# A change to a kernel

A Trainium2 kernel in Tile. Each change is traced through the code before it is run; then its result is given, and at the end why.

## The inputs

From the reference program:

~~~python
D_MODEL = 1024
BATCH = 1
SEQ = 512
DEPTH = 2
N_A_LAYERS = DEPTH // 2
N_B_LAYERS = DEPTH - N_A_LAYERS
LRU_WIDTH = D_MODEL * 3 // 2
LRU_BLOCKS = 16
LRU_BLOCK_W = LRU_WIDTH // LRU_BLOCKS
CONV_WIDTH = 4
LRU_C = 8.0
N_Q_HEADS = 16
N_KV_HEADS = 2
GROUP = N_Q_HEADS // N_KV_HEADS
HEAD_DIM = 64
ATT_WIDTH = N_Q_HEADS * HEAD_DIM
WINDOW = 128
BLOCK = 128
EPS = 1e-6
DEPTH_2 = 1
H_NSA = 4
H_DIL = 6
H_SB = 6
DIL_PAIRS = ((128, 1), (512, 4), (2048, 16))
N_DIL_GROUPS = len(DIL_PAIRS)
H_PER_DIL = H_DIL // N_DIL_GROUPS
CMP_LEN = 32
CMP_STRIDE = 16
CMP_HIDDEN = 128
SEL_BLOCK = 64
SEL_TOPK = 16
WIN_NSA = 512
Q_BLOCK = 128
D_FF = 4 * D_MODEL
N_SOFTMAX_HEADS = H_NSA + H_DIL
RMS_EPS = 1e-6
NEG_INF = -1e30
FORCE_BONUS = 1e4
NSA_Q_W = H_NSA * HEAD_DIM
NSA_KV_W = 6 * HEAD_DIM
NSA_GATE_W = 3 * H_NSA
DIL_W = 3 * H_DIL * HEAD_DIM
SB_W = 3 * H_SB * HEAD_DIM
D_PROJ = NSA_Q_W + NSA_KV_W + NSA_GATE_W + DIL_W + SB_W
D_CAT = (H_NSA + H_PER_DIL + H_SB) * HEAD_DIM
def setup_inputs(seed=0):
    out = dict(first_inputs(seed))
    for name, value in second_inputs(seed + 1).items():
        if name != "x":
            out[name + "_2"] = value
    return out
def setup_inputs(seed=0):
    import zlib
    import numpy as np
    out = dict(_drawn_inputs(seed))
    spreads = {}
    factors = {'a_norm_g': 4.885,
     'a_gate_r_b': 8.0,
     'a_gate_i_b': 8.0,
     'kv_norm_g': 8.0,
     'k_norm_g': 8.0,
     'b_norm_g': 8.0,
     'q_norm_g': 8.0,
     'sinks': 27.627,
     'norm_mix_2': 18.774,
     'norm_mlp_2': 27.88,
     'qk_gain_nsa_2': 40.587,
     'qk_gain_dil_2': 53.004,
     'cmp_pe_2': 24.816}
    for name, (base, spread) in spreads.items():
        noise = np.random.default_rng([zlib.crc32(name.encode()), seed]).standard_normal(out[name].shape)
        drawn = base * np.exp(spread * noise) if base else spread * noise
        out[name] = jnp.asarray(drawn.astype(out[name].dtype))
    for name, factor in factors.items():
        out[name] = (out[name] * factor).astype(out[name].dtype)
    return out
~~~

## The kernel

This version passes the check below. Parts that the changes do not touch are left out, as marked.

~~~python
from contextlib import ExitStack
from itertools import cycle
import numpy as np
import concourse.bass as bass
import concourse.tile as tile
from concourse import mybir
F32 = mybir.dt.float32
F32R = mybir.dt.float32r
I32 = mybir.dt.int32
AF = mybir.ActivationFunctionType
OP = mybir.AluOpType
AX = mybir.AxisListType
P = 128
S = 512
D = 1024
KT = D // P
NB = S // P
# ... lines 18 to 22 left out
SL_DIL = SL_2[:6]
SL_NSA = SL_2[6:]
LN2_HI = 0.693359375
LN2_LO = -2.12194440e-4
ORDER = mybir.DependencyInfo(mybir.DependencyClass.NoSync, mybir.DependencyReason.DATA)
# ... lines 28 to 42 stand in the diff
        pool = lambda name, bufs: ctx.enter_context(tc.tile_pool(name=name, bufs=bufs))
        self.const = pool("const", 1)
        self.xp = pool("xres", 1)
        self.xh = pool("xhl", 2)
        self.wr = pool("wraw", 2)
        self.ws = pool("wsplit", WB)
# ... lines 49 to 54 stand in the diff
        self.tp = ph.enter_context(self.tc.tile_pool(name=name, bufs=1))
        self.roles(**roles)
        return ph
    def roles(self, **roles):
# ... lines 59 to 66 stand in the diff
        if name in ("cms", "cry", "crt"):
            return self.sm.tile([P, 8], F32, name=name, tag=name, bufs=1)[:, :n]
        if name[:2] in ("ms", "hr", "nr", "nv"):
            return self.sm.tile([P, 32], F32, name=name, tag="sd", bufs=6)[:, :n]
        w = 8 if n <= 8 else 32
        return self.sm.tile([P, w], F32, name=name, tag=f"s{w}", bufs=30 if w == 8 else 4)[:, :n]
    def tmp(self, shape, tag, bufs, dt=F32, name=None):
        return self.tp.tile(shape, dt, name=name or tag, tag=tag, bufs=bufs)
# ... lines 75 to 82 left out
    def split(self, hi, lo, src, pool=False):
        self.nc.scalar.activation(hi, src, AF.Copy)
        self.low(lo, src, hi, pool)
# ... lines 86 to 98 left out
    def wchunk(self, src, n, kper, per, gains=None):
        nc = self.nc
        raw = self.wr.tile([P, 1024], F32, name="raw", tag="raw")
        nc.sync.dma_start(raw[:, :kper * n], src)
        out = []
        for k0 in range(0, kper, per):
            ks = range(k0, min(k0 + per, kper))
            m = len(ks) * n
            hi = self.ws.tile([P, 512], F32R, name="whi", tag="whi")[:, :m]
            lo = self.ws.tile([P, 512], F32R, name="wlo", tag="wlo")[:, :m]
            src_ = raw[:, k0 * n:k0 * n + m]
            nc.scalar.activation(hi, src_, AF.Copy)
            self.low(lo, src_, hi, self.pool_low)
            out.append((ks, hi.rearrange("p (k n) -> p k n", n=n), lo.rearrange("p (k n) -> p k n", n=n)))
        return out
    def linear(self, src, kt, n, xs, token_major, banks, kper=2):
        nc = self.nc
        nb = NB if token_major else n // P
        for c in range(kt // kper):
            for ks, hi, lo in self.wchunk(src[c], n, kper, 2 if n <= 256 else 1):
                for b in range(nb):
                    if c == 0 and ks[0] == 0:
                        banks.append(self.ps("d"))
# ... lines 122 to 136 left out
    def linear2(self, src, xs, outs, cls=False):
        nc = self.nc
        banks = []
        for c in range(2):
            for ks, hi, lo in self.wchunk(src[c], 256, 4, 2):
                for b in range(NB):
                    if c == 0 and ks[0] == 0 and b % 2 == 0:
                        banks.append(self.ps("d"))
                    out = banks[b // 2][:, b % 2 * 256:b % 2 * 256 + 256]
                    t = slice(b, None, NB) if cls else slice(b * P, (b + 1) * P)
                    for j in range(2):
                        k = 4 * c + ks[j]
                        xhi, xlo = xs(k)
                        for i, (a_, b_) in enumerate(((xhi, hi), (xhi, lo), (xlo, hi))):
# ... lines 151 to 159 left out
    def run(self, *gens):
        for _ in self.mix(*gens):
            pass
    def mix(self, *gens):
        live = [list(g) + [0.0] if isinstance(g, tuple) else [g, 1.0, 0.0] for g in gens]
        while live:
            for item in list(live):
                item[2] += item[1]
                while item[2] >= 1.0 - 1e-9:
                    item[2] -= 1.0
                    try:
                        next(item[0])
                    except StopIteration:
                        live.remove(item)
                        break
            yield
    def setup(self):
        nc, d, const = self.nc, self.d, self.const
        t = lambda name, shape, dt=F32: const.tile(shape, dt, name=name)
        self.x = [self.xp.tile([P, S], F32, name=f"x{k}") for k in range(KT)]
# ... lines 180 to 191 left out
        ps = self.ps("d")
# ... lines 193 to 206 left out
                self.x2[k // 4] = self.xh.tile([P, 4, 2, S], F32R, name="xhl", tag="xhl")
# ... lines 208 to 218 left out
    def stats(self, bank, sq_tile, rows=True, cls=False):
        nc = self.nc
        acc = []
# ... lines 222 to 231 left out
        ps = self.ps(bank)
# ... lines 233 to 295 left out
    def layer_a(self):
        nc, d = self.nc, self.d
        self.pool_low = False
        with self.phase("a", d="012345", t="67"):
# ... lines 300 to 305 left out
            st = {}
            def branch(g):
# ... lines 308 to 315 left out
                xc, xh = [], []
                for j in range(3):
# ... lines 318 to 323 left out
                    for i in range(3):
                        o = 3 - i
                        nc.vector.scalar_tensor_tensor(c[:, o:], xn[:, :S - o], cw(i), c[:, o:], OP.mult, OP.add)
                    s = self.tmp([P, 2, S], "xcs", 6, F32R)
                    self.split(s[:, 0], s[:, 1], c, True)
                    xc.append(c)
                    xh.append(s)
                st[g] = [xc, xh]
            def gate(g):
                gt = []
                yield from self.linear(d["a_w_in"][2 * g + 1], KT, 384, self.xs, False, gt)
                out = []
                for j in range(3):
# ... lines 337 to 341 left out
                    out.append(gg)
                st[g].append(out)
            def recur(g):
                xc, xh, gates = st[g]
                pairs = [(0, 0), (1, 0), (0, 1), (1, 1), (2, 1), (1, 2), (2, 2)]
                w = [[(hi[:, i], lo[:, i]) for ks, hi, lo in self.wchunk(d["a_bd"][r, g], P, 7, 4) for i in range(len(ks))] for r in range(2)]
                b3 = lambda name: self.tmp([P, 3, S], name, 1)
                la, a3, v3 = b3("la"), b3("a3"), b3("v3")
                for j in range(3):
                    ch = 3 * g + j
                    for r in range(2):
                        ps = self.ps("d")
                        ks = [(i, k) for i, (k, jj) in enumerate(pairs) if jj == j]
                        for n_, (i, k) in enumerate(ks):
                            hi, lo = w[r][i]
                            nc.tensor.matmul(ps, lhsT=hi, rhs=xh[k][:, 0], start=n_ == 0, stop=False)
                            nc.tensor.matmul(ps, lhsT=hi, rhs=xh[k][:, 1], start=False, stop=False)
                            nc.tensor.matmul(ps, lhsT=lo, rhs=xh[k][:, 0], start=False, stop=n_ == len(ks) - 1)
# ... lines 360 to 371 left out
                if g == 3:
                    y.append(self.xh.tile([P, 4, 2, S], F32R, name="y3", tag="xhl"))
                for j in range(3):
# ... lines 375 to 378 left out
                    self.split(y[g][:, j, 0], y[g][:, j, 1], hs, g < 3)
            self.run(branch(0))
            self.run(gate(0))
            self.lam_const()
            for g in range(1, 4):
                self.run(branch(g))
                recur(g - 1)
                self.run(gate(g))
            recur(3)
            ys = lambda k: (y[k // 3][:, k % 3, 0], y[k // 3][:, k % 3, 1])
            self.roles(d="67012345")
            for m in range(2):
# ... lines 391 to 393 left out
                self.run(self.linear(d["a_w_out"][m], 12, 512, ys, False, out), (self.early(4 * m), 0.25))
                self.add_residual(out, 4 * m)
    def head_norm(self, raws, heads, fac=None, off=0):
# ... lines 397 to 404 left out
        wide_ = lambda c: c[:, off:off + NB].unsqueeze(2).to_broadcast([P, NB, heads])
# ... lines 406 to 410 left out
        if fac is not None:
            nc.vector.tensor_tensor(v3(y), v3(y), fac.unsqueeze(1).to_broadcast([P, NB, heads]), OP.mult)
        for t in range(NB):
            r = raws[t][:, :n].rearrange("p (h e) -> p h e", h=heads)
            nc.vector.tensor_tensor(r, r, y[:, t * heads:(t + 1) * heads].unsqueeze(2).to_broadcast([P, heads, 64]), OP.mult)
    def urgent(self):
        return self.tc.high_priority(HI)
    def take(self, banks, n):
        out = []
        with self.urgent():
            for t in range(NB):
                r = self.tmp([P, 256], "raw", self.raws) if n <= 256 else self.nat()
                self.evac(r[:, :n], banks[t][:, :n])
                out.append(r)
        return out
    def flip_in(self, src, n, role="t"):
        ps = self.ps(role)
# ... lines 428 to 430 left out
    def stack(self, src, heads, dst, ts):
        src = src.rearrange("p (h e) -> p h e", h=heads)
        for h0 in range(0, heads, 4):
            s = self.tmp([P, 4, 2, 64], self.stk, self.stks, F32R, "stk")
            self.split(s[:, :, 0], s[:, :, 1], src[:, h0:h0 + 4], True)
# ... lines 436 to 439 left out
    def double(self, src, heads, dst, ts):
        nc = self.nc
        s = self.tmp([P, heads, 2, 2, 64], self.stk, self.stks, F32R, "stk")
        v = src.unsqueeze(2).to_broadcast([P, heads, 2, 64])
        self.split(s[:, :, 0], s[:, :, 1], v)
        yield
        ps = self.flip_in(lambda i: s[:, i // 2, i % 2].rearrange("p u e -> p (u e)").bitcast(F32), 2 * heads)
# ... lines 447 to 450 left out
        nc.vector.tensor_tensor_reduce(p, sc, tab, slope, BIG, OP.add, OP.min, neg)
        nc.scalar.activation(p, p, AF.Exp, bias=neg, scale=-1.0, accum_out=den)
    def acc(self, group, out, lhsT, rhs, last=False):
        mm = self.nc.tensor.matmul(out, lhsT=lhsT, rhs=rhs, start=not group, stop=last)
        for m in group if last else group[:1]:
# ... lines 456 to 462 stand in the diff
        hi, lo = self.tmp([P, 512], "pt", 4, F32R, "pth"), self.tmp([P, 512], "pt", 4, F32R, "ptl")
        self.split(hi[:, :n], lo[:, :n], ps[:, :n])
        return hi, lo
    def vsplit(self, dst, src, heads, scale):
        v = src.rearrange("p (h e) -> p h e", h=heads)
        self.nc.scalar.activation(dst[:, :, 0:64], v, AF.Copy, scale=scale)
        self.nc.vector.scalar_tensor_tensor(dst[:, :, 64:128], v, scale, dst[:, :, 0:64].bitcast(F32), OP.mult, OP.subtract)
    def fold(self, out, o, n, j):
        if n == 512:
            for c in (0, 256):
                self.fold(out[:, c:c + 256], o[:, c:c + 256], 256, j)
            return
        a_, b_ = slice(64 * j, 64 * j + 64), slice(64 - 64 * j, 128 - 64 * j)
        t = self.tmp([P, 256], "fold", 2)
        tv = t if len(o.shape) == 2 else t.rearrange("p (a q) -> p a q", a=o.shape[1])
        ov = out if len(o.shape) == 2 else out.rearrange("p (a q) -> p a q", a=o.shape[1])
        self.nc.scalar.activation(tv[a_], o[b_], AF.Copy)
        self.nc.vector.tensor_tensor(ov[a_], o[a_], tv[a_], OP.add)
    def pipeline(self, units):
        depth = max(len(u) for u in units)
        for i in range(len(units) + depth - 1):
            for j in range(depth):
                if 0 <= i - j < len(units) and j < len(units[i - j]):
                    units[i - j][j]()
            yield
    @staticmethod
    def idle(n):
        for _ in range(n):
            yield
    @staticmethod
    def seq(*gs):
        for g in gs:
            yield from g
    def layer_b(self):
        nc, d = self.nc, self.d
        self.pool_low, self.nats, self.pbs, self.stks, self.raws, self.pw, self.stk = True, 1, 5, 3, 8, 528, "stk"
        with self.phase("b", d="01", s="234", t="5", o="67"):
# ... lines 500 to 504 left out
            def consts():
                yield from self.idle(3)
# ... lines 507 to 509 left out
                yield from self.idle(6)
                nc.vector.tensor_scalar(nsink, self.rows[:, 512:528], -1.0, None, OP.mult)
                nc.vector.tensor_tensor(gqk, self.rows[:, 0:64], self.rows[:, 64:128], OP.mult)
                yield from self.idle(5)
                nc.vector.tensor_scalar(self.rb, self.rb, 0.5, None, OP.mult)
            vx = one("vx", [P, NB, 2, P], F32R)
            kt = one("kt", [P, 2, 2, S], F32R)
            big = lambda name: self.tmp([P, 4, 2, S], "big", 3, F32R, name)
            q, y, gate = {}, {}, {}
            ready, late = set(), {}
            def q_chunk(c, half):
                banks = []
                yield from self.linear2(d["b_w_q"][2 * c + half], self.xs, banks)
# ... lines 523 to 529 left out
                for t in range(NB):
                    yield from self.stack(raws[t], 4, q[c][:, 4 * half:4 * half + 4], slice(t * P, (t + 1) * P))
            def kv_chunk():
                banks = []
                x2, done = [big("xk0"), big("xk1")], {}
                def xk(k):
                    t = x2[k // 4]
                    if k not in done:
                        done[k] = t[:, k % 4, 0], t[:, k % 4, 1]
                        g = self.gains[:, 1, k:k + 1]
                        nc.scalar.activation(done[k][0], self.x[k], AF.Copy, scale=g)
                        nc.vector.scalar_tensor_tensor(done[k][1], self.x[k], g, done[k][0].bitcast(F32), OP.mult, OP.subtract)
                    return done[k]
                yield from self.linear2(d["w_kv"], xk, banks)
# ... lines 544 to 546 left out
                done.clear()
# ... lines 548 to 552 left out
                for t in range(NB):
                    r = raws[t][:, :P].rearrange("p (h e) -> p h e", h=2)
                    nc.vector.tensor_tensor(r, r, gqk.unsqueeze(1).to_broadcast([P, 2, 64]), OP.mult)
                    yield from self.double(r, 2, kt, slice(t * P, (t + 1) * P))
            def g_chunk(c, half):
                banks = []
                yield from self.linear(d["b_w_g"][2 * c + half], KT, 256, self.xs, False, banks, kper=4)
                for j in range(2):
                    hp = 2 * half + j
                    g = gate[c, hp] = self.tmp([P, S], "gate", 4)
# ... lines 563 to 567 left out
                    if (c, hp) in late:
                        late.pop((c, hp))()
                    yield
            def attend(c):
                y[c] = big("y")
                units = []
                for hp in range(4):
                    ctx = {}
                    for b in range(NB):
                        units.append(unit(c, hp, b, ctx))
                yield from self.pipeline(units)
            def unit(c, hp, b, ctx):
                nk = 2 if b else 1
                n = nk * P
                u = {}
                def s1():
                    sc = self.ps("s")
                    p = u["p"] = self.ptile().rearrange("p (j n) -> p j n", j=2)
# ... lines 586 to 588 left out
                    for j in range(2):
                        h = 2 * hp + j
                        out = sc[:, j * 256:j * 256 + n]
                        for i in range(2):
                            nc.tensor.matmul(out, lhsT=q[c][:, h, b * P:(b + 1) * P],
                                             rhs=kt[:, c, i, (b + 1 - nk) * P:(b + 1) * P], start=i == 0, stop=i == 1)
# ... lines 595 to 602 left out
                def s1b():
                    p, den = u["p"], u["den"]
                    nc.vector.reciprocal(den, den)
                    if c == 1 and (hp, b) >= POOL_FROM:
                        nc.gpsimd.tensor_tensor(p[:, :, :n], p[:, :, :n], den.unsqueeze(2).to_broadcast([P, 2, n]), OP.mult)
# ... lines 608 to 610 left out
                def s2():
                    u["pt"] = self.turned2([u["p"][:, j, i * P:(i + 1) * P] for i in range(nk) for j in range(2)])
                def s3():
# ... lines 614 to 617 left out
                    for i in range(nk):
# ... lines 619 to 639 left out
            ys = lambda k: (y[k // 4][:, k % 4, 0], y[k // 4][:, k % 4, 1])
# ... lines 641 to 658 left out
        self.roles(d=order)
# ... lines 660 to 662 left out
    def head(gen, n):
        for _ in range(n):
            try:
                next(gen)
            except StopIteration:
                return
            yield
    def mixers(self):
        nc, d = self.nc, self.d
        self.pool_low, self.nats, self.pbs, self.stks, self.raws, self.pw, self.stk = True, 3, PB, 3, RW, 512, "nat"
        with self.phase("c", d="01", s="234", t="5", o="67"):
# ... lines 674 to 687 left out
            vc = t("vc", [P, P])
            tk, vst, cat = {}, {}, {}
# ... lines 690 to 781 left out
            def dil_chunk(g, name, gains, fac, off):
# ... lines 783 to 790 left out
                for b in range(NB):
                    if gains:
                        v = raws[b][:, 256 - 64 * gains:].rearrange("p (h e) -> p h e", e=64)
                        nc.vector.tensor_tensor(v, v, gk[:, 3].unsqueeze(1).to_broadcast([P, gains, 64]), OP.mult)
                    ps = self.flip_in(lambda i: raws[b][:, i * P:(i + 1) * P], 2)
                    ts = slice(b * P, (b + 1) * P)
                    self.split(dst[:, :, 0, ts], dst[:, :, 1, ts], ps[:, :256].rearrange("p (i t) -> p i t", i=2))
                    yield
            def scores(out, q, k, rows, qs, ks):
                for i, (a_, b_) in enumerate(((0, 0), (0, 1), (1, 0))):
                    nc.tensor.matmul(out, lhsT=q[rows, a_, qs], rhs=k[rows, b_, ks], start=i == 0, stop=i == 2)
            def stick(p):
                ctx = {}
                return [stick_unit(p, j, bp, ctx) for j in range(2) for bp in range(2)]
            def stick_unit(pr, j, bp, ctx):
                rows = slice(64 * j, 64 * j + 64)
                u = {"p": [], "pt": []}
                def s1(k):
                    def f():
# ... lines 810 to 812 left out
                        qk = tk["s", pr]
                        scores(sc[:, :n], qk[:, 0], qk[:, 1], rows, slice(b * P, n), slice(0, n))
                        beta, fail = self.ptile(), self.ptile()
# ... lines 816 to 821 left out
                        u["p"].append(beta)
                    return f
                def s2():
                    blk = lambda k, i: u["p"][k][:, i * P:(i + 1) * P]
                    for i0 in range(0, 2 * bp + 2, 2):
                        ii = [i for i in (i0, i0 + 1) if i <= 2 * bp + 1]
                        u["pt"].append(self.turned2([blk(k, i) for i in ii for k in range(2) if k or i <= 2 * bp]))
                def s3():
                    if bp == 0:
                        ctx["o", j], ctx["g", j] = self.ps("o"), []
                    o, group = ctx["o", j], ctx["g", j]
                    c0 = 256 * bp
                    for i in range(2 * bp + 2):
# ... lines 835 to 837 left out
                        for e in range(2):
                            self.acc(group, out, vst[pr][:, i, j], pt[e][:, at:at + w], bp == 1 and i == 3 and e == 1)
                    if bp == 1:
                        if j == 0:
                            ctx["y"] = self.tmp([P, S], "y", YB)
                        self.fold(ctx["y"], o, 512, j)
                        if j == 1:
                            tk["y", pr] = ctx["y"]
                return [s1(0), s1(1), s2, s3]
            def compress():
                for c in range(2):
                    ww = self.ptile()[:, :512].rearrange("p (l n) -> p l n", n=32)
# ... lines 850 to 852 left out
                    for i in range(2):
                        nc.vector.tensor_tensor(ww[:, 8 * i:8 * i + 8, :31], wv[:, 0::2, i:i + 31],
                                                pe[:, c, 8 * i:8 * i + 8].unsqueeze(2).to_broadcast([P, 8, 31]), OP.add)
                    self.split(wx[:, :, 0], wx[:, :, 1], ww)
                    yield
                    hid = self.ps("k")
                    for part in range(4):
                        raw1 = self.nat()
                        both = c4("w1", [P, 4, 2, P], tag="cat")
                        nc.sync.dma_start(raw1, d["cmp_w1"][c, part])
                        r1 = raw1.rearrange("p (l n) -> p l n", n=P)
                        self.split(both[:, :, 0], both[:, :, 1], r1, True)
# ... lines 865 to 882 left out
                    nc.vector.tensor_scalar(h4, u.unsqueeze(1).to_broadcast([P, 4, 32]), 0.5, None, OP.mult)
                    ps = self.ps("k")
                    nc.tensor.matmul(ps[:, 0:64], lhsT=h4.rearrange("p a n -> p (a n)"), rhs=w2[:, c], start=True, stop=True)
                    if c == 1:
                        nc.vector.tensor_copy(vc[:, 0:64], ps[:, 0:64])
# ... lines 888 to 899 left out
                    self.split(s[0], s[1], kn.unsqueeze(1).to_broadcast([P, 2, 64]), True)
# ... lines 901 to 903 left out
            def cmp_unit(b):
                u = {}
                b4 = lambda v: v.unsqueeze(2).to_broadcast([P, 4, 32])
                def s1():
                    sc = self.ps("s")
                    for h in range(4):
                        for i in range(2):
                            nc.tensor.matmul(sc[:, 32 * h:32 * h + 32], lhsT=tk["nq"][:, h, b * P:(b + 1) * P], rhs=kc[:, i],
                                             start=i == 0, stop=i == 1)
                    s = u["s"] = tiny([P, 4, 32])
                    ng, dn, cf = self.small(4, "cng"), self.small(4, "cdn"), self.small(4, "ccf")
                    nc.vector.tensor_tensor(s, sc[:, :P].rearrange("p (h n) -> p h n", h=4),
                                            ctab[:, b].unsqueeze(1).to_broadcast([P, 4, 32]), OP.add)
                    nc.vector.tensor_tensor(s, s, b4(self.fac[:, 28:32]), OP.mult)
                    nc.vector.tensor_reduce(ng, s, AX.X, OP.min)
                    nc.vector.tensor_scalar(ng, ng, 1e29, None, OP.min)
                    nc.vector.tensor_tensor(s, s, b4(ng), OP.subtract)
                    nc.scalar.activation(s, s, AF.Exp, scale=-1.0)
                    nc.vector.tensor_reduce(dn, s, AX.X, OP.add)
                    nc.vector.tensor_scalar(dn, dn, 1e-30, None, OP.max)
                    nc.vector.reciprocal(cf, dn)
                    nc.vector.tensor_tensor(cf, cf, g12[:, b].rearrange("p (h c) -> p h c", h=4)[:, :, 0], OP.mult)
# ... lines 926 to 932 stand in the diff
                ctx = {}
                return [nsa_unit(pr, b, r, ctx) for b in range(NB) for r in range(2)]
            def nsa_unit(pr, b, r, ctx):
                n = (b + 1) * P
                u = {"p": [], "pt": []}
                def s1():
                    den, neg = self.small(2, "den"), self.small(2, "neg")
                    scs = [self.ps("s") for _ in range(2)]
                    for j in range(2):
                        for i in range(2):
                            nc.tensor.matmul(scs[j][:, :n], lhsT=tk["nq"][:, 2 * pr + j, b * P:n], rhs=tk["nk"][:, r, i, :n],
                                             start=i == 0, stop=i == 1)
                    for j in range(2):
                        p = self.ptile()
                        self.softmax(p[:, :n], scs[j][:, :n], cons[:, 512 - n:512], SL_NSA[2 * pr + j], neg[:, j:j + 1], den[:, j:j + 1])
                        u["p"].append(p)
                    u["den"] = den
                def s2():
# ... lines 951 to 954 left out
                    for j in range(2):
                        p = u["p"][j]
                        nc.gpsimd.tensor_tensor(p[:, :n], p[:, :n], den[:, j:j + 1].to_broadcast([P, n]), OP.mult)
                def s3():
                    for i0 in range(0, b + 1, 2):
                        u["pt"].append(self.turned2([u["p"][j][:, i * P:(i + 1) * P] for i in range(i0, min(i0 + 2, b + 1)) for j in range(2)]))
                def s4():
                    if r == 0 and b % 2 == 0:
                        ctx["o"], ctx["g"] = self.ps("o"), []
                    o, group = ctx["o"], ctx["g"]
                    out = o[:, (b % 2) * 256:(b % 2) * 256 + 256]
                    for i in range(b + 1):
                        at = i % 2 * 256
                        for e in range(2):
# ... lines 969 to 975 stand in the diff
                        ctx["y"] = self.tmp([P, S], "y", YB)
                    ov = o.rearrange("p (b j q) -> p b j q", b=2, j=2)
                    half = ctx["y"][:, (b // 2) * 256:(b // 2) * 256 + 256]
                    for j in range(2):
                        self.fold(half, ov[:, :, j], 256, j)
                    if b == NB - 1:
                        cat[pr] = c4("cat", [P, 2, S], tag="cat")
                        self.split(cat[pr][:, 0], cat[pr][:, 1], ctx["y"], True)
                return [s1, s2, s3, s4]
            def dil_head(h, ctx):
                rows = slice(64 * h, 64 * h + 64)
                p0, p12 = [], []
                st = {}
                def near(bp):
                    def f():
                        if bp == 0:
# ... lines 992 to 998 stand in the diff
                            scores(sc[:, 256 * k:256 * k + n], tk["dn"][:, 0], tk["dn"][:, 1], rows, slice(b * P, (b + 1) * P),
                                   slice((b + 1) * P - n, (b + 1) * P))
                        for k in range(2):
                            b = 2 * bp + k
                            n = min(b + 1, 2) * P
                            self.softmax(p[:, 256 * k:256 * k + n], sc[:, 256 * k:256 * k + n], cons[:, 768 - n:768],
                                         SL_DIL[h], st["n0"][:, b:b + 1], st["d0"][:, b:b + 1])
                        p0.append(p)
                    return f
# ... lines 1008 to 1014 stand in the diff
                        for c in range(4):
                            s = slice(c * P, (c + 1) * P)
                            at = slice(4 * g + c, 4 * g + c + 1)
                            self.softmax(p[:, s], sc[:, s], cons[:, 768 + P * g:896 + P * g], SL_DIL[2 + 2 * g + h],
                                         st["n1"][:, at], st["d1"][:, at])
                        p12.append(p)
                    return f
                def merge():
                    v = nc.vector
                    g2 = lambda a: a.rearrange("p (g c) -> p g c", g=2)
                    over = lambda a: a.unsqueeze(1).to_broadcast([P, 2, 4])
                    n1, d1, n0, d0 = st["n1"], st["d1"], st["n0"], st["d0"]
# ... lines 1027 to 1030 left out
                    v.tensor_tensor(d1, d1, w1, OP.mult)
                    v.tensor_tensor(d1[:, 0:4], d1[:, 0:4], d1[:, 4:8], OP.add)
                    ex = self.small(32, "ex").rearrange("p (c s b) -> p c s b", c=4, s=2)
                    per = lambda a: a.unsqueeze(2).to_broadcast([P, 4, 4])
                    sel = bsel.unsqueeze(1).to_broadcast([P, 4, 4])
                    v.tensor_tensor(ex[:, :, 0], per(m1), sel, OP.mult)
                    v.tensor_tensor(ex[:, :, 1], per(d1[:, 0:4]), sel, OP.mult)
# ... lines 1038 to 1048 left out
                    v.tensor_tensor(d0, d0, w0[:, 0:4], OP.mult)
                    v.tensor_tensor(tt, cv[:, 4:8], w0[:, 4:8], OP.mult)
                    v.tensor_tensor(tt, tt, d0, OP.add)
# ... lines 1052 to 1061 left out
                    st["w0"], st["w1"] = w0, w1
                def scale():
                    for bp in range(2):
                        a = P if bp == 0 else 0
                        if bp == 0:
                            nc.vector.tensor_scalar(p0[0][:, 0:P], p0[0][:, 0:P], st["w0"][:, 0:1], None, OP.mult)
                            nc.vector.tensor_scalar(p0[0][:, 256:512], p0[0][:, 256:512], st["w0"][:, 1:2], None, OP.mult)
                        else:
                            v = p0[1][:, :512].rearrange("p (b n) -> p b n", b=2)
                            nc.vector.tensor_tensor(v, v, st["w0"][:, 2:4].unsqueeze(2).to_broadcast([P, 2, 256]), OP.mult)
                    for g in range(2):
                        v = p12[g][:, :512].rearrange("p (c n) -> p c n", c=4)
                        eng = nc.gpsimd if g else nc.vector
                        eng.tensor_tensor(v, v, st["w1"][:, 4 * g:4 * g + 4].unsqueeze(2).to_broadcast([P, 4, P]), OP.mult)
# ... lines 1076 to 1079 left out
                def pv0(half):
                    def f():
# ... lines 1082 to 1087 left out
                        for k in range(2):
                            i = half + 2 * k
                            w = 256 if i < 3 else P
                            for e in range(2):
                                self.acc(ctx["g"], ctx["o"][:, i * P:i * P + w], vst["d0"][:, i, h], pt[e][:, 256 * k:256 * k + w],
# ... lines 1093 to 1095 left out
                        if h == 0:
                            ctx["y"] = self.tmp([P, S], "y", YB)
# ... lines 1098 to 1100 left out
                def pv12(g):
                    def f():
                        pt = self.turned2([p12[g][:, c * P:(c + 1) * P] for c in range(4)])
                        for c in range(4):
                            for e in range(2):
                                self.acc(ctx["g"], ctx["o"][:, c * P:(c + 1) * P], vst["d1" if g == 0 else "d2"][:, c, h],
                                         pt[e][:, c * P:(c + 1) * P], g == 1 and c == 3 and e == 1)
                        if g == 1:
                            o = ctx["o"].rearrange("p (c n) -> p n c", c=4)
                            y = ctx["y"].rearrange("p (n c) -> p n c", c=4)
                            t = self.tmp([P, S], "y", YB).rearrange("p (n c) -> p n c", c=4)
# ... lines 1112 to 1115 left out
                            if h == 1:
                                tk["y", 3] = ctx["y"]
                    return f
                return [near(0), near(1), far(0), far(1)], [merge, scale], [pv0(0), pv0(1), pv12(0), pv12(1)]
            def dil():
                pk = self.tmp([P, 1032], "wct", 1, name="pick")
                pick[:] = [pk[:, :512], pk[:, 512:1024]]
                for i in range(2):
                    nc.sync.dma_start(pick[i], d["pick"][i])
                ctx = {}
                a_, b_ = dil_head(0, ctx), dil_head(1, ctx)
                for f in a_[0] + a_[1]:
                    f()
                    yield
                for f, g in zip(a_[2], b_[0]):
                    f()
                    g()
                    yield
                for f in b_[1] + b_[2]:
                    f()
                    yield
            pick = []
            nsa_q, nsa_k, raw, cmp = q_chunk(), k_chunk(), raw_chunk(), compress()
# ... lines 1139 to 1173 stand in the diff
            for j in range(4):
                if j == 2:
                    self.prep(self.gains[:, 4])
                self.run(self.out_part(d["w_out_2"][j][2:3], 2, lambda k: ys(4 + k), j), (self.early(4) if j > 1 else self.idle(0), 1.0))
    def out_part(self, src, kt, xs, j):
        banks = []
        yield from self.linear(src, kt, 256, xs, False, banks)
        self.add_residual(banks, 2 * j)
        yield
    def mlp(self):
# ... lines 1184 to 1186 left out
        with self.phase("m", d="0123", t="7", e="4567"):
            t = lambda name, bufs: self.tmp([P, S], name, bufs)
# ... lines 1189 to 1192 left out
            def up(g):
                banks = []
                yield from self.linear(d["w_up"][g], KT, 512, self.xs, False, banks)
# ... lines 1196 to 1205 left out
            def down(c):
                w = [[self.tmp([P, 2, S], "wd", WD) for _ in range(2)] for _ in range(4)]
# ... lines 1208 to 1224 left out
                for n, (s, m, fs, fm) in enumerate(steps):
                    bank = [self.ps("e") for _ in range(2)]
                    ops = []
                    for p in range(4):
# ... lines 1229 to 1233 left out
                        self.split(sh, sl, s[p], p in POOL_S[c])
                        wh, wl = (self.ws.tile([P, 512], F32R, name=n_, tag=n_) for n_ in ("whi", "wlo"))
                        self.split(wh, wl, m[p], p in POOL_D[c])
                        ops.append(((sh, wh), (sh, wl), (sl, wh)))
# ... lines 1238 to 1248 left out
            def product(bank, ops, p, i):
                for k, (x_, y_) in enumerate(ops[0]):
                    nc.tensor.matmul(bank, lhsT=x_[:, i * P:(i + 1) * P], rhs=y_, start=p == 0 and k == 0, stop=p == 3 and k == 2)
            def collect(c, n, i, bank, s):
# ... lines 1253 to 1259 left out
                def finish(acc, part, tok, col, more=None):
                    r = r2[:, 2 * tok + i:2 * tok + i + 1]
                    v(acc, acc, part, OP.add)
                    nc.vector.scalar_tensor_tensor(acc, acc, r, turned(2 * tok + i, col), OP.mult, OP.add)
                    if more is not None:
                        nc.vector.scalar_tensor_tensor(acc, more, r, acc, OP.mult, OP.add)
                    nc.sync.dma_start(d["out"][2 * tok + i][:, col], acc)
# ... lines 1267 to 1281 left out
            self.run(up(0), stats)
            nc.vector.tensor_tensor(r2, self.rstd[:, :NB], self.rstd[:, :NB], OP.mult)
            self.roles(d="4567")
            self.run(up(1))
            self.roles(d="0123")
            for c in range(4):
                dn = down(c)
                if c < 3:
                    self.run(up(2 * c + 2))
                self.run(self.head(dn, 20))
                if c < 3:
                    self.run(up(2 * c + 3))
                self.run(dn)
# ... lines 1295 to 1309 left out
def arrange(i):
# ... lines 1311 to 1340 left out
    kv, gt, dl, st = 256, 640, 652, 1804
    h = lambda j: r(kv + 64 * j, kv + 64 * j + 64)
    dil = lambda j: r(dl + P * j, dl + P * j + P)
# ... lines 1344 to 1397 left out
~~~

## The check

Each version is built for the chip and then run in the instruction-level simulator with its race detector on. The run must end, and the outputs must be finite and agree with the reference within bounds. A version can fail by a data race, a semaphore race, a deadlock, NaN or inf, wrong values, a read of memory that it has not written, or a refusal by the build. The simulator fills memory that was never written with NaN and refuses most reads of bytes that still belong to an earlier tile. Tile gives a tile its slot at its first write; tiles of one tag take their slots in the order in which the code first writes them, while other ready work may be reordered; a deadlock over slots is found when the kernel is built.

## Change 1, to the kernel above

~~~diff
--- before.py
+++ after.py
@@ -28,15 +28,16 @@
 HI = 0
 POOL_FROM = (0, 0)
 YS = 4
-DP = 5
-PT = 3
+PQ = (4, 4)
+Q = [0.5, 0.5, 1.0, 0.3]
+ORDER_C = ["nq", "nk", "ss1", "svs", "d0", "dvs", "d1", "d2", "ss2", "out1"]
 RL, HB, WD, ZB, SP_ = 3, 14, 8, 8, 12
 POOL_S = [(), (), (), (0, 1, 2, 3)]
 POOL_D = [(1, 3), (1, 3), (1, 3), (1, 3)]
 NI = 0
 WB = 6
-A8, C4, RW, PB, YB = 4, 4, 4, 6, 3
-R = [1.0, 6.0, 0.713, 4.0, 4.0, 6.0, 4.0, 2.0, 2.4, 4.0, 2.0, 1.0]
+A8, C4, RW, PB, YB = 4, 5, 5, 6, 3
+R = [1.0, 6.0, 0.713, 4.0, 4.0, 6.0, 4.0, 2.0, 2.4, 4.0, 2.0, 4.0]
 class Program:
     def __init__(self, ctx, tc, d):
         self.ctx, self.tc, self.nc, self.d = ctx, tc, tc.nc, d
@@ -49,6 +50,7 @@
         self.sm = pool("small", 40)
         self.psum = ctx.enter_context(tc.tile_pool(name="psum", bufs=1, space=bass.MemoryType.PSUM))
         self.flip = 0
+        self.q = ""
         self.role = {}
     def phase(self, name, **roles):
         ph = ExitStack()
@@ -59,8 +61,10 @@
         for k, v in roles.items():
             self.role[k] = self.role[v] if v in self.role else cycle(v)
     def ps(self, role):
+        if role in "so":
+            role += self.q
         tag = "b" + next(self.role[role])
-        return self.psum.tile([P, 512], F32, name="ps_" + role, tag=tag, bufs=1)
+        return self.psum.tile([P, 512], F32, name="ps_" + role[0], tag=tag, bufs=1)
     def small(self, n, name="c"):
         if name in ("nry", "r64", "rh"):
             return self.sm.tile([P, 8], F32, name=name, tag=name, bufs=2)[:, :n]
@@ -456,7 +460,7 @@
             self.tc.add_manual_dep(mm.ins, m.name, ORDER, reason="one group per bank")
         group.append(mm.ins)
     def ptile(self):
-        return self.tmp([P, self.pw], "p", self.pbs)
+        return self.tmp([P, self.pw], "p" + self.q, self.pbs if not self.q else PQ[int(self.q) - 1])
     def turned2(self, blocks):
         n = len(blocks) * P
         ps = self.flip_in(lambda i: blocks[i], len(blocks), "s")
@@ -926,7 +930,7 @@
                     nc.vector.tensor_tensor(s, s, b4(cf), OP.mult)
                 def s2():
                     ps = self.flip_in(lambda i: u["s"].rearrange("p h n -> p (h n)"), 1, "s")
-                    nc.vector.tensor_tensor(ct[:, b], ps[:, :P].unsqueeze(1).to_broadcast([P, 2, P]),
+                    nc.vector.tensor_tensor(ct[0][:, b], ps[:, :P].unsqueeze(1).to_broadcast([P, 2, P]),
                                             hsel.unsqueeze(2).to_broadcast([P, 2, P]), OP.mult)
                 return [s1, s2]
             def nsa(pr):
@@ -969,7 +973,7 @@
                             self.acc(group, out, vst["n"][:, i, r], u["pt"][i // 2][e][:, at:at + 256])
                     if r == 1:
                         g = slice(64 * pr, 64 * pr + 64)
-                        self.acc(group, out, vc[g, :], ct[g, b].rearrange("p j q -> p (j q)"), b % 2 == 1)
+                        self.acc(group, out, vc[g, :], ct[0][g, b].rearrange("p j q -> p (j q)"), b % 2 == 1)
                     if b % 2 == 0 or r == 0:
                         return
                     if b == 1:
@@ -992,7 +996,7 @@
                             st["n0"], st["d0"] = self.small(4, "n0"), self.small(4, "d0")
                             st["n1"], st["d1"] = self.small(8, "n1"), self.small(8, "d1")
                         sc = self.ps("s")
-                        p = self.tmp([P, 512], "dp", DP)
+                        p = self.ptile()
                         for k in range(2):
                             b = 2 * bp + k
                             n = min(b + 1, 2) * P
@@ -1008,7 +1012,7 @@
                 def far(g):
                     def f():
                         sc = self.ps("s")
-                        p = self.tmp([P, 512], "dp", DP)
+                        p = self.ptile()
                         for c in range(4):
                             s = slice(c * P, (c + 1) * P)
                             scores(sc[:, s], tk["dq"][:, g], tk["dk"][:, g], rows, s, s)
@@ -1139,35 +1143,65 @@
             svs, dvs = v_chunk(5, stick_v), v_chunk(6, dil_v, 4)
             ds = [dil_chunk(2, "dn", 2, self.fac[:, 20:24], 0), dil_chunk(3, "dq", 0, self.fac[:, 24:28], 4), dil_chunk(4, "dk", 4, None, 4)]
             ss = [stick_chunk(p) for p in range(3)]
-            h = lambda g: self.head(g, 16)
+            self.q = "1"
             self.run(self.head(ss[0], 8), self.stats("t", lambda: self.ptile()[:, :S], cls=True), consts())
+            self.q = ""
             self.roles(d="2346")
             self.run(self.head(raw, 32), ss[0])
             next(raw)
-            self.roles(d="01", o="6", k="7")
-            att = self.pipeline(stick(0))
-            self.run(self.seq(h(nsa_q), h(nsa_k), self.head(ss[1], 8)),
-                     (att, R[4]), (self.seq(raw, self.mix(cmp, self.seq(nsa_q, nsa_k))), R[5]))
-            self.run(att)
-            self.roles(o="67")
-            ct = self.tmp([P, 1032], "wct", 1, name="ct")[:, :1024].rearrange("p (b j q) -> p b j q", b=NB, j=2)
-            un = nsa(0)
-            att = self.pipeline(un[:2] + [cmp_unit(b) for b in range(NB)] + un[2:] + nsa(1))
-            self.run(self.seq(h(svs), h(ds[0]), h(ds[1])),
-                     (self.seq(raw, self.mix(cmp, self.seq(nsa_q, nsa_k)), self.mix((att, R[6]), self.seq(ss[1], svs, ds[0]))), R[7]))
-            self.run(att)
-            att = self.pipeline(stick(1))
-            self.run(self.seq(h(ds[2]), h(dvs), self.head(ss[2], 8)), (self.mix((att, R[8]), self.seq(svs, ds[0], ds[1], ds[2], dvs, ss[2])), R[9]))
-            self.run(att)
-            late = self.xh.tile([P, 4, 2, S], F32R, name="late", tag="xhl")
-            parts = lambda k: cat[k] if k < 2 else late[:, k - 2]
+            self.roles(d="01", s1="23", o1="6", s2="4", o2="7", t="5", k="6")
+            done = {"ss0"}
+            ct = []
+            def nsa_all():
+                self.roles(s1="23")
+                ct.append(self.tmp([P, 1032], "wct", 1, name="ct")[:, :1024].rearrange("p (b j q) -> p b j q", b=NB, j=2))
+                un = nsa(0)
+                return self.pipeline(un[:2] + [cmp_unit(b) for b in range(NB)] + un[2:] + nsa(1))
+            late = []
+            parts = lambda k: cat[k] if k < 2 else late[0][:, k - 2]
             ys = lambda k: (parts(k)[:, 0], parts(k)[:, 1])
-            put = lambda i, k: self.split(late[:, i, 0], late[:, i, 1], tk["y", k], True)
-            att = self.mix(self.seq(ds[2], dvs, dil()), (self.seq(ss[2], self.pipeline(stick(2))), R[11]))
-            put(0, 0)
-            put(1, 1)
-            self.run(self.seq(*(self.out_part(d["w_out_2"][j][0:2], 4, ys, j) for j in range(4))), (att, R[10]))
-            self.run(att)
+            put = lambda i, k: self.split(late[0][:, i, 0], late[0][:, i, 1], tk["y", k], True)
+            def out1():
+                late.append(self.xh.tile([P, 4, 2, S], F32R, name="late", tag="xhl"))
+                put(0, 0)
+                put(1, 1)
+                for j in range(4):
+                    yield from self.out_part(d["w_out_2"][j][0:2], 4, ys, j)
+            gens = {"nq": (nsa_q, 16), "nk": (nsa_k, 16), "ss1": (ss[1], 8), "ss2": (ss[2], 8), "svs": (svs, 16), "dvs": (dvs, 16),
+                    "d0": (ds[0], 16), "d1": (ds[1], 16), "d2": (ds[2], 16), "out1": (out1(), 99)}
+            need = {"out1": {"nsa", "st0", "st1"}}
+            dense = [(n,) + gens[n] for n in ORDER_C]
+            tails = [("raw", raw)]
+            queues = [("", tails, Q[0]), ("1", [("cmp", lambda: cmp, {"raw"})], Q[1]),
+                      ("1", [("nsa", nsa_all, {"nq", "nk", "cmp"}), ("dil", dil, {"raw", "d0", "d1", "d2", "dvs"})], Q[2]),
+                      ("2", [(f"st{p}", (lambda p: lambda: self.pipeline(stick(p)))(p), {f"ss{p}"} | ({"svs"} if p else set())) for p in range(3)], Q[3])]
+            credit = [0.0] * 4
+            live = [None] * 4
+            while dense or any(q[1] for q in queues) or any(live):
+                if dense and need.get(dense[0][0], set()) <= done:
+                    name, gen, n = dense[0]
+                    self.q = ""
+                    alive = next(gen, "end") != "end"
+                    dense[0] = (name, gen, n - 1)
+                    if not alive or n == 1:
+                        dense.pop(0)
+                        if alive:
+                            tails.append((name, gen))
+                for i, (q, items, rate) in enumerate(queues):
+                    if live[i] is None and items and (len(items[0]) == 2 or items[0][2] <= done):
+                        it = items.pop(0)
+                        self.q = q
+                        live[i] = (it[0], it[1] if len(it) == 2 else it[1]())
+                    if live[i] is None:
+                        continue
+                    credit[i] += rate
+                    while credit[i] >= 1 and live[i]:
+                        credit[i] -= 1
+                        self.q = q
+                        if next(live[i][1], "end") == "end":
+                            done.add(live[i][0])
+                            live[i] = None
+            self.q = ""
             put(2, 2)
             put(3, 3)
             self.roles(d="01234567")
~~~

### Trace

1. The hunks, in order.
 - Constants: `DP` and `PT` go. `PQ = (4, 4)`, `Q` and `ORDER_C` arrive. `C4` and `RW` go from 4 to 5, and `R[11]` changes.
 - `self.q = ""` is new state.
 - `ps`: role "s" or "o" gets the suffix `self.q`, which picks PSUM bank tags.
 - `ptile`: the tag becomes "p" + q, with `PQ[int(q) - 1]` slots when q is set.
 - `ct` becomes a one-element list in `cmp_unit` and `nsa_unit`.
 - `dil_head`: tag "dp" (5 slots) becomes `self.ptile()`.
 - The schedule of `mixers` becomes a loop over one dense stream and four queues, with banks `d="01", s1="23", o1="6", s2="4", o2="7", t="5", k="6"`.

2. Are all role names defined before use? The first run sets `self.q = "1"`, but the printed part uses `self.stats("t", ...)` and a chunk head, and `linear` takes role "d". `role in "so"` is false for "d", "t" and "k". Later "s1", "o1", "s2" and "o2" are set before the loop, and q "" still has "s" and "o" from `self.phase("c", ...)`. No printed line asks for a missing key.

3. Does the Python loop end? `done` gains a name when its queue entry ends.
 - "raw" opens `tails`; dense entries are appended to that same list.
 - `out1` needs nsa, st0 and st1, and is last in `ORDER_C`, so it blocks no chunk.
 - It ends before 99 steps, is popped without entering `done`, and nobody waits for it.
 - dil needs raw, d0, d1, d2 and dvs, which all come from the tails.
 - A chunk that ended inside its head would never enter `done`. The chunk bodies are left out, so that stays open but unsupported.

4. `ct` and "wct". `ct.append(...)` runs when `nsa_all()` is called, before any `cmp_unit` step. `ct[0][:, b]` is written by s2 of the cmp units. The reads are in `nsa_unit` s4 at r == 1. The first is un[1], b = 0: un[1] is at position 1, so its s4 is at iteration 4. cmp b=0 is at position 2, so its s2 is at iteration 3, written before. For b = 3 all cmp units are long past. `pk` uses the same tag in `dil`, which follows nsa in the same queue. Both close on the queue order.

5. Space. "dp" at 5 × 2 KiB goes. "p" at 6 × 2 KiB becomes p1 and p2 at 4 × 2 KiB each, if nothing takes a ptile under q "". One more "cat" slot adds 4 KiB if `C4` counts it, and one more "raw" slot adds 1 KiB. The total cannot be formed, and known growth is small.

6. The "pt" tag (4 slots) is shared by queues 1 and 2. `nsa_unit` s3 for b = 3 makes 2 `turned2` calls, so 4 tiles, within one step. Stick s2 for bp = 1 also makes 4 within one step. Each step's tiles are contiguous in code order, and their readers use only o banks. A later step waits for earlier readers that do not depend on it. No cycle arises from this tag alone.

7. The "p1" tag in the nsa pipeline. Slots: PQ[0] = 4. `nsa_unit` s1 calls `self.ptile()` twice. The last read of those tiles is in s3: `self.turned2([u["p"][j][:, ...]])`. `pipeline` emits, at iteration i, s1(u_i), s2(u_{i-1}), s3(u_{i-2}), s4(u_{i-3}). Positions: un[0] 0, un[1] 1, cmp 2 to 5, un[2] 6, un[3] 7, un[4] 8.
 - Iterations 0 and 1: 4 p1 tiles. s3 of both is emitted by iteration 3, while only cmp units start, and these use `tiny`. No trouble.
 - Iteration 6: un[2] takes 2 slots. Iteration 7: un[3] takes 2. All four are held.
 - Iteration 8: s1(un[4]) asks for a third pair; s3(un[2]), which would free the first pair, is emitted later in the same iteration.
 The question is whether s3(un[2]) can proceed while s1(un[4]) is stuck.

8. Banks at iteration 8. s1 does `scs = [self.ps("s") for _ in range(2)]`. Under q "1" the role is s1 = "23", two banks, so un[4] occupies both 2 and 3. Each score tile is read by `tensor_tensor_reduce(p, sc, ...)`, whose output is the p tile. That instruction is the first write of p, so it needs a p1 slot. Until it runs, the score tile is not released.
 s3(un[2]) calls `turned2`, which does `self.flip_in(..., "s")`, again role s1: bank 2 or 3. Its tile has bufs=1 and is first written after un[4]'s score tile on the same tag, since tiles of one tag are first written in code order.

9. The cycle. The softmax of un[4] waits for a p1 slot. That slot is released by the transposes of s3(un[2]), the last readers of un[2]'s p tiles. Those transposes write a tile on bank 2 or 3, which waits for un[4]'s scores to be released. Those scores are released only by the softmax of un[4]. Could un[3] free a slot instead? Its s3 is at iteration 9, on the same banks and later still. Could reordering help? The slot order within a tag is fixed, so no. Before the change the tag had `self.pbs` = `PB` = 6 slots, exactly three pairs, so the softmax never waited on s3. The constants 4 and 6 therefore differ where it matters.

10. Stick in queue 2 looks alike. p2 has 4 slots. s1(k) takes `beta, fail = self.ptile(), self.ptile()`, and beta is kept until s2. At iteration 2, u_0 holds two betas, u_1 one, and u_2 asks for two more: five live. s2(u_0) transposes through role s2 = "4", the single bank where u_2's score would sit. In the same iteration s1(1) of u_1 also needs two. Lines 816 to 821 are left out, so the exact moment at which beta and fail are written is not seen; this points to the same kind of cycle, possibly earlier.

11. dil with 4 slots. Head 0 fills four; near(0) of head 1 wants the fifth while pv0(1) of head 0, which follows, presumably still reads p0[0] (its block list is left out). Each step takes one s1 bank: pv0(0) on one, near(0) on the other, pv0(1) back on the first. The alternation keeps the transposes off the held bank. This closes on the cycle over "23".

12. Weighing. Names, `ct` order, "pt" and dil hold on the printed lines. The nsa pipeline needs six p1 tiles against four, with both score banks held; the cycle does not depend on timing. The slot allocation is done at build, so the forecast is a deadlock found there, before any numeric check.

Verdict before the run: it deadlocks (chance of passing: 7 in 100).

### Result

The version deadlocked.

~~~text
DeadlockException: Deadlock detected!
Tile ps_s_5458 (needed by I-5459, InstMatmult from kernel.py::805) is waiting for a slot of tag 'b4' of pool 'psum' (bufs=1); all of that tag's slots are held by ps_s_5447.
Tile p2_5451 (needed by I-5454, InstActivation from kernel.py::821) is waiting for a slot of tag 'p2' (without tag= or offset=, a tile's tag is its name) of pool 'c' (bufs=4); all of that tag's slots are held by p2_5347, p2_5382, p2_5393, p2_5452.
Tile ps_s_6388 (needed by I-6389, InstMatmult from kernel.py::433) is waiting for a slot of tag 'b3' of pool 'psum' (bufs=1); all of that tag's slots are held by ps_s_6351.
Tile ps_s_6435 (needed by I-6436, InstMatmult from kernel.py::433) is waiting for a slot of tag 'b2' of pool 'psum' (bufs=1); all of that tag's slots are held by ps_s_6391.
Tile ps_t_7279 (needed by I-7280, InstMatmult from kernel.py::433) is waiting for a slot of tag 'b5' of pool 'psum' (bufs=1); all of that tag's slots are held by ps_t_7221.
Tile dn_7219 (needed by I-7224, InstActivation from kernel.py::88) is waiting for a slot of tag 'a8' of pool 'c' (bufs=4); all of that tag's slots are held by nk_6029, nq_5587, sqk_4967, sqk_6318.
Tile vd_7430 (needed by I-7432, InstActivation from kernel.py::472) is waiting for a slot of tag 'c4' of pool 'c' (bufs=5); all of that tag's slots are held by vd0_5265, vn_6030, vst_5264, vst_6537, vst_6538.
Tile ps_d_7410 (needed by I-7411, InstMatmult from kernel.py::155) is waiting for a slot of tag 'b0' of pool 'psum' (bufs=1); all of that tag's slots are held by ps_d_6823.
Tile ps_d_7423 (needed by I-7424, InstMatmult from kernel.py::155) is waiting for a slot of tag 'b1' of pool 'psum' (bufs=1); all of that tag's slots are held by ps_d_6911.
[cut]
~~~

## Trying a fix

Step 10 found it: p2_5451 cannot join p2_5347, p2_5382, p2_5393 and p2_5452 in four slots, and tag b4 stays with ps_s_5447. Steps 7 to 9 hold the twin in p1. Emitting deeper stages first lowers both needs to four without enlarging PQ.

~~~diff
--- before.py
+++ after.py
@@ -486,5 +486,5 @@
         depth = max(len(u) for u in units)
         for i in range(len(units) + depth - 1):
-            for j in range(depth):
+            for j in (reversed(range(depth)) if self.q else range(depth)):
                 if 0 <= i - j < len(units) and j < len(units[i - j]):
                     units[i - j][j]()
~~~

Under a set q, stick holds at most two betas when s1(0) asks for two more, and nsa holds one pair when it asks for the next: four each, with the freeing transposes earlier in the code. No space is added and layer_b keeps its order. The first compression tile is still written before its read. Risks remain in shared tags such as y, a8, c4 and pt, whose full order over the queues rests partly on left-out chunk bodies. Chance of passing: 72 in 100.

The patched version passed the check.

The run confirms that the patched order builds and passes, though not on a chip. It cures the deadlock: older stages are emitted first, so `PQ = (4, 4)`, the banks and the four queues stay. It gives up emitting a new unit's scores ahead of the older units' transposes on the same banks. The reversal also covers the `nsa` pipeline, where no run tested it alone. That beta and fail peak at four rests partly on left-out lines.

## Why change 1 failed

The deciding rule: tiles of one tag are first written in code order, as the stated check says, and a slot stays held until its readers are done. Before the change the `s` role had three banks, and six `p` slots covered the five live tiles, and also the six that are live when unit 1 takes its second pair after unit 2's `fail` is released. With four slots in `p2`, unit 2's pair meets three held betas and only one of its two tiles fits. Its scores then stay in b4, and the transposes of unit 0 that would free two betas come behind them on that same bank.

On a chip. The build stops while the instructions are being ordered, so no program exists and nothing reaches a chip.

The trace in hindsight. The lead cause was not the one printed: steps 7 to 9 put the deadlock in the `nsa` pipeline on `p1`, while the message shows `p2` and b4. Step 10 had the reported cycle, with the right count of "five live", but ranked it as a likeness that was "possibly earlier". The printed b2 and b3 holders are not a consecutive pair such as one `scs` would give, so the message does not show step 9's cycle; whether that one deadlocks alone was not run. The patched version reverses that pipeline too, since it also runs under a set `self.q`. Steps 3, 10 and 11 rested partly on left-out lines. On beta and fail, which step 10 left open, the message shows p2_5452 in the fourth slot beside three others, while p2_5451 waits. Step 9's "never waited on s3" is too strong: with six slots un[5] still reuses the pair of un[2], but the s3 that frees it stands earlier in the code.

To carry over. When a software pipeline is moved to its own smaller pool tag and fewer PSUM banks, count the live tiles, in emission order, in every trip up to the stage that frees slots, since the peak need not fall in the first one. If a new stage holds the bank that the freeing stage needs, the slots must cover the most tiles live at once before that stage.
